# A change to a kernel

A Trainium2 kernel in raw Bass. Each change is traced through the code before it is run; then its result is given, and at the end why.

## The inputs

From the reference program:

~~~python
D_MODEL = 2048
BATCH = 1
SEQ = 256
DEPTH = 2
CHUNK = 64
Q_BLOCK = 128
N_A = DEPTH // 2
N_B = DEPTH - N_A
CONV_E = D_MODEL
CONV_WIDTH = 31
DIFF_HEADS = 8
DIFF_HEAD_DIM = 128
DIFF_QK = DIFF_HEADS * 2 * DIFF_HEAD_DIM
DIFF_V = DIFF_HEADS * 2 * DIFF_HEAD_DIM
EPS = 1e-6
DEPTH_2 = 1
SB_HEADS = 8
SB_HEAD_DIM = 128
SB_WIDTH = SB_HEADS * SB_HEAD_DIM
MLA_HEADS = 8
MLA_NOPE_DIM = 128
MLA_ROPE_DIM = 64
MLA_QK_DIM = MLA_NOPE_DIM + MLA_ROPE_DIM
MLA_V_DIM = 128
MLA_WIDTH = MLA_HEADS * MLA_V_DIM
Q_LORA_RANK = 512
KV_LORA_RANK = 256
ROPE_THETA = 10000.0
D_MIX = SB_WIDTH + MLA_WIDTH
IN_SPLITS = (SB_WIDTH, SB_WIDTH, SB_WIDTH, SB_WIDTH,
             Q_LORA_RANK, KV_LORA_RANK, MLA_ROPE_DIM, MLA_WIDTH)
D_IN = sum(IN_SPLITS)
_drawn_inputs = setup_inputs
def setup_inputs(seed=0):
    out = dict(first_inputs(seed))
    for name, value in second_inputs(seed + 1).items():
        if name != "x":
            out[name + "_2"] = value
    return out
def setup_inputs(seed=0):
    import zlib
    import numpy as np
    out = dict(_drawn_inputs(seed))
    spreads = {}
    factors = {'a_norm_g': 3.519,
     'a_ln_g': 4.238,
     'a_ln_b': 4.827,
     'kv_norm_g': 4.303,
     'k_norm_g': 5.376,
     'b_norm_g': 4.44,
     'b_q_norm_g': 5.962,
     'b_lambda': 4.225,
     'b_subln_g': 21.717,
     'q_norm_w_2': 30.462,
     'kv_norm_w_2': 19.667,
     'pre_norm_w_2': 2.962,
     'post_norm_w_2': 49.4}
    for name, (base, spread) in spreads.items():
        noise = np.random.default_rng([zlib.crc32(name.encode()), seed]).standard_normal(out[name].shape)
        drawn = base * np.exp(spread * noise) if base else spread * noise
        out[name] = __import__('jax').numpy.asarray(drawn.astype(out[name].dtype))
    for name, factor in factors.items():
        out[name] = (out[name] * factor).astype(out[name].dtype)
    return out
~~~

## The kernel

This version passes the check below. Parts that the changes do not touch are left out, as marked.

~~~python
import math
import numpy as np
import concourse.bass as bass
from concourse import mybir
from contextlib import ExitStack
F32 = mybir.dt.float32
F32R = mybir.dt.float32r
ACT = mybir.ActivationFunctionType
ALU = mybir.AluOpType
AX = mybir.AxisListType
P = 128
SEQ = 256
TT = SEQ // P
D = 2048
KT = D // P
NC = 512
TAPS = 31
PAD = TAPS - 1
EPS = 1e-6
DH = 128
ROT = 64
HEADS = 8
LAM_INIT = 0.8 - 0.6 * math.exp(-0.3 * (2 - 1))
MASKED = -2.0 ** 100
ROPE_THETA = 10000.0
UP = list(range(KT))
CHUNKS = []
# ... lines 28 to 43 left out
C_Z, C_OUT, C_K, C_V, C_Q, C_ZB, C_OUTB = 8, 12, 16, 20, 24, 28, 32
C_CQ, C_CKV, C_QR, C_QN, C_KN, C_VN, C_SBQ, C_SBK, C_SBV, C_MG, C_SG, C_OUT2 = 36, 37, 38, 39, 41, 43, 45, 47, 49, 51, 53, 55
TURNED = set(range(C_QN, C_VN))
BY_HEADS = {C_QR: (DH + ROT, ROT)}
BY_HEADS.update({c: (DH + ROT, DH) for c in range(C_QN, C_KN)})
BY_HEADS.update({c: (2 * DH, DH) for c in range(C_KN, C_SBQ)})
NCH = len(CHUNKS)
SEVEN = [dict(c=C_V + 2, which="A", quads=(0, 2, 4, 6), kept=0), dict(c=C_Q, which="B", quads=(3, 5), kept=1)]
# ... lines 52 to 58 left out
IN_SEVEN = {c: n for n, g in enumerate(SEVEN) for c in (g["c"], g["c"] + 1)}
UNITS = [(c, i) for c in range(NCH) for i in range(len(CHUNKS[c][3]) // 2)]
for first in (C_OUT, C_OUTB):
# ... lines 62 to 71 left out
DONE = [max(u for u, (c, _) in enumerate(UNITS) if c == n) + 1 for n in range(NCH)]
JUST_DONE = {u: c for c, u in enumerate(DONE)}
FIRST = [next(u for u, (c, _) in enumerate(UNITS) if c == n) for n in range(NCH)] + [len(UNITS)]
NU = len(UNITS)
for g in SEVEN:
    g["units"] = [UNITS.index((g["c"], i)) for i in g["quads"]]
SEVEN_AT = {u: n for n, u in enumerate(u for g in SEVEN for u in g["units"])}
BY_PARTS = [n for n, g in enumerate(SEVEN) for _ in g["quads"]]
KEEP_PAIRS = [max(len(g["quads"]) for g in SEVEN if g["kept"] == n) for n in range(2)]
KEEP_AT = [FIRST[C_V + 2] - 8, FIRST[C_Q] - 1]
HALF_SPLIT = {u + 1 for u in SEVEN_AT}
RAW, RAW_WIDE, PARTS = 4, 6, 3
WIDE_FROM, WIDE_TO = 0, 100
RAW_SLOT = [u % (RAW_WIDE if WIDE_FROM <= u < WIDE_TO else RAW) for u in range(NU)]
LOADS = [2 if c in BY_HEADS else 1 for c, _ in UNITS]
RAW_LOADED = [16 * sum(LOADS[v] for v in range(u + 1) if RAW_SLOT[v] == RAW_SLOT[u]) for u in range(NU)]
RAW_PREV = [max([v for v in range(max(0, u - 8), u) if RAW_SLOT[v] == RAW_SLOT[u]], default=None) for u in range(NU)]
AHEAD = PARTS - 1
LAST = FIRST[NCH - 1]
KEPT = [LAST + s for s in range(4, 8)]
PARTS_WIDE, WIDE_SPLIT = 5, range(15, 105)
PART_SLOT = [u % (PARTS_WIDE if u in WIDE_SPLIT else PARTS) for u in range(NU)]
PART_PREV = [max([v for v in range(max(0, u - 10), u) if PART_SLOT[v] == PART_SLOT[u]], default=None) for u in range(NU)]
SPLIT_AT = [v - AHEAD - min((max(v - WIDE_SPLIT[PARTS - 1], 0) + 1) // 2, PARTS_WIDE - PARTS) * (v in WIDE_SPLIT) for v in range(NU + PARTS_WIDE)]
def splits_at(u):
    if u > LAST:
        return {1: [LAST + 3, LAST + 4], 2: [LAST + 5, LAST + 6], 3: [LAST + 7]}.get(u - LAST, [])
    return [v for v in range(u + AHEAD, u + PARTS_WIDE) if SPLIT_AT[v] == u]
CONV_FROM = [19, 35, 51, 67]
POOL_FROM, POOL_TO = 18, 92
LO_BY_POOL = [POOL_FROM <= u < POOL_TO for u in range(NU)]
LO_READY = [("w_lo_pool" if LO_BY_POOL[u] else "w_lo_ready", LO_BY_POOL[:u + 1].count(LO_BY_POOL[u])) for u in range(NU)]
PAIRS, SUMS, ADDENDS = [6, 6, 6, 7], 5, 3
PAIR_FROM = [sum(PAIRS[:j]) for j in range(5)]
SOLO_TAPS, PAIR_TAPS = [], []
# ... lines 107 to 111 left out
CONV_TO = 92
ACT_LEAD, DVE_LEAD, PAIR_LAG = -15, 30, 5
PE_ROOM = {u: 27 + 9 * (u % 16 == 3) + 9 * (u in (40, 56, 72, 88)) for u in range(16, CONV_TO + 4)}
ACT_ELSE = {u: 10 + {0: 12, 4: 10, 8: 12}.get(u % 16, 0) for u in range(16, CONV_TO)}
DVE_ELSE = {u: (0 if LO_BY_POOL[u + AHEAD] else 12) + {0: 12, 9: 12}.get(u % 16, 0) for u in range(16, CONV_TO)}
CONV_OPS = {u: [] for u in range(CONV_FROM[0], CONV_TO)}
PAIRS_AT = {u: [] for u in range(CONV_FROM[0], CONV_TO)}
STATS_AT = []
# ... lines 120 to 152 left out
MOMENTS_AT = STATS_AT[3]
NORM_AT = [MOMENTS_AT + at for at in (2, 3, 9, 12)]
Z_EVAC_AT = [73, 80, 89, 96]
Z_AT = [93, 96, 101, 103]
ROPE_AT = FIRST[C_V] + 6
STAGED = {(m, j): [FIRST[c0 + j + 1] + at for at in (0, 1, 3)] for m, c0 in (("k", C_K), ("q", C_Q)) for j in range(4)}
STAGED["q", 0] = [FIRST[C_Q + 2] + at for at in (0, 1, 3)]
STAGED["q", 1] = [FIRST[C_Q + 2] + at for at in (4, 5, 7)]
DIFF_FROM, DIFF_STEP = FIRST[C_ZB] - 9, 5
MLA_FROM, MLA_STEP = FIRST[C_SBQ] + 3, 5
SB_FROM, SB_STEP = FIRST[C_MG], 4
Z2_AT = [FIRST[C_ZB] + at for at in (10, 20, 25, 32)]
GATE_AT = [FIRST[C_ZB] + at for at in (11, 12, 21, 22, 26, 27, 33, 35)]
OG_AT = [FIRST[C_ZB] + at for at in (14, 24, 29, 37)]
QU_AT = [FIRST[C_QN + 1] + 1, FIRST[C_KN]]
CKV_AT = FIRST[C_QR] + 3
HG_AT = {"mg": [FIRST[C_MG + 1] + 5, FIRST[C_SG] + 5], "sg": [FIRST[C_SG + 1] + 5, FIRST[C_OUT2] + 4]}
EVENTS = [(f"x{j}", "direct") for j in range(8)] + [(f"y{j}", "copy") for j in range(4)]
# ... lines 171 to 178 left out
X_AT = [None, None, 3, 4, 6, 7, 8, 9]
X_LOAD_AT = [None, 2, 4, 5, 7, 8, 9, 10]
HALVED = 3
ROWS_LOAD_AT = (8, 9, 10, 11)
N_SMALL, SMALL_AT = 3, 4
SQUARES_AT = (9, 11)
WARM = 11
T_EVENTS = [(n, k) for n, k in EVENTS if k not in ("kept", "direct")]
T_NO = {n: i for i, (n, _) in enumerate(T_EVENTS)}
LO_NO = {n: i for i, n in enumerate([n for n, k in EVENTS if k != "copy"])}
MUL_NO = {n: i for i, n in enumerate([n for n, k in EVENTS if k == "mul"])}
COPY_NO = {n: i for i, n in enumerate([n for n, k in EVENTS if k == "copy"])}
RS = [("x", 2), ("ln", 2), ("x1", 2)] + [(f"k{j}", 8) for j in range(4)] + [(f"q{j}", 8) for j in range(3)]
RS += [("o0", 2), ("q3", 8)] + [(f"o{h}", 2) for h in range(1, HEADS)] + [("x2", 2), ("cq", 2), ("ckv", 2)]
RS_NO = {n: i for i, (n, _) in enumerate(RS)}
SS_NO = {n: i for i, n in enumerate([n for n, _ in RS if n not in ("x", "ln")])}
BY_DVE = set(range(C_OUT, C_V)) | set(range(C_Q, C_ZB)) | set(range(C_OUTB, C_CQ)) | set(range(C_OUT2, NCH))
ROWS = {}
# ... lines 197 to 200 left out
NROWS = sum(k for _, k in ROWS.values())
PI_A = 6.28125
PI_B = float(np.float32(np.round((2 * math.pi - PI_A) * 2 ** 20) / 2 ** 20))
PI_C = 2 * math.pi - PI_A - PI_B
ROUND = 12582912.0
PI_LOW = 3.1415925
SEMS = """x0_loaded x1_loaded x2_loaded x3_loaded x4_loaded x5_loaded x6_loaded x7_loaded w_first_loaded x_rows_loaded columns_loaded rows_loaded post_gain_loaded out_stored
# ... lines 208 to 222 left out
def hybrid_program(nc, t, out):
    with ExitStack() as ctx:
        def sb(name, shape, dt=F32):
            return ctx.enter_context(nc.sbuf_tensor(name, shape, dt))
        S = {n: ctx.enter_context(nc.semaphore(n)) for n in SEMS}
        with nc.sbuf_tensor("x_res_r", [P, TT, D], F32R) as x_res_r:
            pass
        x_res = sb("x_res", [P, TT, D])
        with nc.sbuf_tensor("tap_products", [P, SUMS + ADDENDS, 4, SEQ], F32) as tap_products:
# ... lines 232 to 234 left out
        with nc.sbuf_tensor("room_a", [P, KT * SEQ], F32) as room_a:
# ... lines 236 to 238 left out
        with nc.sbuf_tensor("w_raw", [P, RAW_WIDE, 2 * NC], F32) as w_raw:
            pass
        sb("w_raw_room", [P, RAW, 2 * NC])
        with nc.sbuf_tensor("heads_out_r", [P, 4, TT, 2 * DH], F32R) as heads_out_r:
# ... lines 243 to 246 left out
        with nc.sbuf_tensor("stage_r", [P, 2, TT, NC], F32R) as stage_r:
            pass
        stage = sb("stage", [P, 2, TT, NC])
        with nc.sbuf_tensor("work_r", [P, 2, 384], F32R) as work_r:
            pass
        work = sb("work", [P, 2, 384])
        with nc.sbuf_tensor("probs_r", [P, 384], F32R) as probs_r:
# ... lines 254 to 258 left out
        after = sb("after", [P, P], F32R)
        ones = sb("ones", [P, P])
        neg_ones = sb("neg_ones", [P, P], F32R)
        with nc.sbuf_tensor("keep", [P, 2, 384], F32R) as keep:
# ... lines 263 to 266 left out
        with nc.sbuf_tensor("conv_room", [P, KT * (PAD + 2 * SEQ + TAPS) + 2 * SEQ + 4 * P], F32):
            with nc.sbuf_tensor("w_more", [P, 4, 2 * NC], F32R) as w_more:
                pass
        with nc.sbuf_tensor("aux_r", [P, 14592], F32R) as aux_r:
            pass
        aux = sb("aux", [P, 14592])
        PS = ctx.enter_context(nc.psum_tensor("PS", [P, 8, NC], F32))
        def view(at, *shape):
            n = int(np.prod(shape))
            a = aux[:, at:at + n]
            if len(shape) == 3:
                return a.rearrange("p (a b c) -> p a b c", a=shape[0], b=shape[1])
            return a.rearrange("p (a b) -> p a b", a=shape[0]) if len(shape) == 2 else a
# ... lines 280 to 303 left out
        def small(n):
            cursor[0] += n
            return st[:, cursor[0] - n:cursor[0]]
# ... lines 307 to 325 left out
        def rows_of(room, at, step, n, w):
            return room[:, at:at + n * step].rearrange("p (a b) -> p a b", a=n)[:, :, 0:w]
        def in_pairs(a, b):
            return [(a[0], b[0]), (a[0], b[1]), (a[1], b[0])]
        d_probs_lo = aux_r[:, 3 * KT * SEQ + 4 * SEQ:3 * KT * SEQ + 4 * SEQ + 384]
        def d_v_hi(h):
            return rows_of(aux_r, 3 * KT * SEQ + 2 * SEQ * (h % 2), SEQ, TT, SEQ)
        def d_v(room, h):
            return room[:, 2 * KT * SEQ:3 * KT * SEQ].rearrange("p (t n) -> p t n", t=TT)[:, :, 256 * h:256 * h + 256]
        def gain(name, i):
            r, _ = ROWS[name]
            return gains[:, r + i:r + i + 1]
        def act_hi(which, k):
            return hi[which][:, k, :]
        def chunk_bank(c, tok, w=None):
            return PS[:, 2 * (c % 2) + tok, 0:(w or CHUNKS[c][2])]
        def w_view(ring, slot, w):
            return ring[:, slot, 0:2 * w].rearrange("p (k n) -> p k n", k=2)
        def split_slot(u):
            w = CHUNKS[UNITS[u][0]][2]
            if u in KEPT:
                m = KEPT.index(u)
                return (hi["B"].rearrange("p k s -> p (k s)")[:, 2 * w * m:2 * w * (m + 1)],
                        lo["B"].rearrange("p k s -> p (k s)")[:, 2 * w * m:2 * w * (m + 1)])
            n = PART_SLOT[u]
            if n < PARTS:
                return w_hi[:, n, 0:2 * w], w_lo[:, n, 0:2 * w]
            return tuple(w_more[:, 2 * (n - PARTS) + i, :] for i in range(2))
        def bank_pair(i):
            return PS[:, 4 + i, :].rearrange("p (c s) -> p c s", c=2)
        def seven_acts(n):
            return aux[:, KT * SEQ:KT * SEQ + 512 * n].rearrange("p (k t n) -> p k t n", k=2 * n, t=TT)
        def seven_acts_hi(n):
            return aux_r[:, KT * SEQ:KT * SEQ + 512 * n].rearrange("p (m q n) -> p m q n", m=4, q=n)
        def seven_sums(room, n):
            return room[:, KT * SEQ + 2048:KT * SEQ + 2048 + 512 * n].rearrange("p (m q n) -> p m q n", m=4, q=n)
        def sum_room(n, half, all_r):
            if n % 2:
                return (aux_r if all_r else aux)[:, (3 * KT * SEQ + half * 2 * NC):(3 * KT * SEQ + (half + 1) * 2 * NC)]
            if SEVEN[BY_PARTS[n]]["c"] >= C_Q:
                room = hi["A"].rearrange("p k s -> p (k s)") if all_r else room_a
                return room[:, half * 2 * NC:(half + 1) * 2 * NC]
            return (aux_r if all_r else aux)[:, 2 * KT * SEQ:3 * KT * SEQ].rearrange("p (t n) -> p t n", t=TT)\
                [:, half, 2 * NC:4 * NC]
        def sum_pair(n, half):
            return sum_room(n, half, False)
        def sum_pair_lo(n, half):
            return sum_room(n, half, True)
        def sum_pair_hi(n, half):
            if n % 2:
                return heads_out_r[:, 2 * half:2 * half + 2, :, :].rearrange("p a b c -> p (a b c)")
            return stage_r[:, half, :, :].rearrange("p a b -> p (a b)")
        def joined(c, tok):
            if c < C_Q:
                return vals[:, tok, (c - C_V) * NC:(c - C_V + 1) * NC]
            return room_a[:, 2048 + (c - C_Q) * NC + 2 * tok * NC:2048 + (c - C_Q + 1) * NC + 2 * tok * NC]
        def chunk_source(c, tok):
            return joined(c, tok) if c in IN_SEVEN else chunk_bank(c, tok)
        def source_done(eng, c):
            if c in IN_SEVEN:
                eng.wait_ge(S["sevens_joined"], joins(c))
            else:
                chunk_done(eng, c)
        def sb_weight(h):
            return junk[:, 384 * (h % 2):384 * (h % 2) + 384]
        def tap_sums(i, n=1):
            return PS[:, 6 + i // 2, i % 2 * SEQ:(i % 2 + n) * SEQ]
        def pair_products(n, i):
            return tap_products[:, SUMS + n % ADDENDS if i else n % SUMS, :, :]
        def pair_summed(eng, n):
            eng.wait_ge(S[f"pair{n % SUMS}_summed"], 16 * (n // SUMS + 1))
        def chunk_done(eng, c):
            eng.wait_ge(S["units_done"], DONE[c])
        def transposed(eng, name):
            eng.wait_ge(S["t_full"], T_NO[name] + 1)
# ... lines 401 to 403 left out
            def load_x(j):
                sp.dma_start(x_t[:, 2 * j:2 * j + 2, :], t["x_t"][:, 2 * j:2 * j + 2, :]).then_inc(S[f"x{j}_loaded"], 16)
            n_rows = [0]
            def load_rows(dst, src):
                n_rows[0] += 16
                sp.dma_start(dst, src).then_inc(S["rows_loaded"], 16)
# ... lines 410 to 496 left out
        def _(act):
            n_chain = [0]
            def link(ins):
                n_chain[0] += 1
                ins.then_inc(S["act_chain"], 1)
                act.wait_ge(S["act_chain"], n_chain[0])
            EXP_LN, SILU, SIGMOID = "natural_log_exp_and_others", "silu_and_others", "sigmoid_and_others"
            table = [None]
            def want(name):
                if table[0] != name:
                    nc.scalar.preload_act_table_set(name)
                    table[0] = name
# ... lines 509 to 533 left out
            def hi_parts(name, which, k0, gain_name, tiles=range(4), src=None):
                if src is None:
                    src = lambda i: bank_pair(i // 2)[:, i % 2, :]
                    transposed(act, name)
                else:
                    act.wait_ge(S[f"{name}_loaded"], 16)
                for i in tiles:
                    g = gain(gain_name, k0 + i)
                    ins = nc.scalar.activation(act_hi(which, k0 + i), src(i), ACT.Copy, scale=g)
                    if i % 2:
                        ins.then_inc(S["t_hi_ready"], 1)
            def guess(name):
                want(EXP_LN)
                act.wait_ge(S["var_ready"], RS_NO[name] + 1)
                link(nc.scalar.activation(root[name]["ln"], root[name]["v"], ACT.Ln))
                nc.scalar.activation(root[name]["y"], root[name]["ln"], ACT.Exp, scale=-0.5)\
                    .then_inc(S["guess_ready"], 1)
            def squares_of_rows(name, tok):
                ins = nc.scalar.activation(junk, x_res[:, tok, :], ACT.Square,
                                           accum_out=root[name]["ss"][:, tok:tok + 1])
                if tok == 0:
                    link(ins)
                else:
                    ins.then_inc(S["sumsq_ready"], 1)
            def squares_of_chunk(c, w, name, scale):
                for tok in range(TT):
                    ins = nc.scalar.activation(work[:, :, :].rearrange("p a b -> p (a b)")[:, 0:w],
                                               chunk_bank(c, tok, w), ACT.Square,
                                               scale=scale[:, tok:tok + 1],
                                               accum_out=root[name]["ss"][:, tok:tok + 1])
                    if tok == 0:
                        link(ins)
                ins.then_inc(S["sumsq_ready"], 1)
# ... lines 567 to 581 left out
            def evacuate(c, dst, func, scale, w=None, last=True):
                if func in (ACT.Silu, ACT.Sigmoid):
                    want(SILU if func == ACT.Silu else SIGMOID)
                chunk_done(act, c)
                for tok in range(TT):
                    ins = nc.scalar.activation(dst(tok), chunk_bank(c, tok, w), func,
                                               scale=1.0 if scale is None else scale[:, tok:tok + 1])
                if last:
                    ins.then_inc(S["chunk_read_act"], 1)
                return ins
            def copy_pairs(name, dst, scale, n=2):
                transposed(act, name)
                for i in range(n):
                    ins = nc.scalar.activation(dst(i), bank_pair(i), ACT.Copy, scale=scale)
                ins.then_inc(S["t_copied"], 1)
            def stage_at(i):
                return lambda tok: stage[:, i, tok, :]
            def z_stage(j):
                return stage_at(j) if j < 2 else lambda tok: z_late[:, 2 * (j - 2) + tok, :]
            r_x, r_x1, r_x2 = root["x"]["r"], root["x1"]["r"], root["x2"]["r"]
            want(EXP_LN)
            def x_parts(j):
                hi_parts(f"x{j}", "A", 2 * j, "a_norm_g", tiles=range(2), src=lambda i: x_t[:, 2 * j + i, :])
# ... lines 605 to 607 left out
            for u, (c, s) in enumerate(UNITS):
# ... lines 609 to 633 left out
                for g in SEVEN:
                    if u == g["units"][-1] + 2:
                        act.wait_ge(S["units_done"], u)
                        nc.scalar.activation(joined(g["c"], 0), PS[:, 4, :], ACT.Copy).then_inc(S["sevens_first"], 1)
                for v in splits_at(u):
                    split(v)
                if u + 2 in SEVEN_AT:
                    n = SEVEN_AT[u + 2]
                    for half in range(2):
                        act.wait_ge(S["sums_made"], 2 * n + half + 1)
                        nc.scalar.activation(sum_pair_hi(n, half), sum_pair(n, half), ACT.Copy)\
                            .then_inc(S["sums_hi"], 1)
# ... lines 646 to 687 left out
                if done < C_Z and done % 2:
                    j = done // 2
                    if j:
                        transposed(act, f"y{j - 1}")
                    ins = evacuate(done, lambda tok: chunk_bank(done, tok), ACT.Sigmoid, r_x, last=False)
                    ins.then_inc(S["sig_ready"], 1)
                if s == 3 and 2 <= c <= C_Z and c % 2 == 0:
# ... lines 695 to 757 left out
                for m, c0, j, dst, scale in ([("k", C_K, j, k_t, 1.0) for j in range(4)]
# ... lines 759 to 774 left out
                    if u == STAGED[m, j][2]:
                        copy_pairs(f"{m}{j}", lambda i: dst[:, 4 * j + 2 * i:4 * j + 2 * i + 2, :], scale)
                if s == 0 and C_V < c <= C_V + 4 and c - 1 not in IN_SEVEN:
                    j = c - C_V - 1
                    evacuate(c - 1, lambda tok: vals[:, tok, j * NC:(j + 1) * NC], ACT.Copy, r_x1)
# ... lines 780 to 855 left out
                if u == FIRST[C_QN]:
                    chunk_done(act, C_QR)
                    for tok in range(TT):
                        ins = nc.scalar.activation(qu_stage[:, tok, :], chunk_bank(C_QR, tok), ACT.Copy)
                    ins.then_inc(S["chunk_read_act"], 1)
                if u == CKV_AT:
# ... lines 862 to 877 left out
                if s == 0 and c - 1 in TURNED:
# ... lines 879 to 881 left out
                    for i in range(2):
                        at = 4 * (j % 2) + 2 * i
                        ins = nc.scalar.activation(dst[:, at:at + 2, :],
                                                   chunk_bank(c - 1, i).rearrange("p (h n) -> p h n", h=2), ACT.Copy,
                                                   scale=scale)
                    ins.then_inc(S["chunk_read_act"], 1)
# ... lines 888 to 965 left out
        def _(dve):
            n_chain = [0]
            V = nc.vector
            V.memset(ones[:, :], 1.0).then_inc(S["ones_ready"], 1)
            def note(ins):
                n_chain[0] += 1
                ins.then_inc(S["dve_chain"], 1)
                return n_chain[0]
            def link(ins):
                dve.wait_ge(S["dve_chain"], note(ins))
            def split(u):
                if u >= NU or LO_BY_POOL[u]:
# ... lines 978 to 994 left out
            def differences(u):
                n, at = SEVEN_AT[u], RAW_SLOT[u]
                assert RAW_SLOT[u + 1] == at + 1
                for v in (u, u + 1):
                    dve.wait_ge(S[f"w{RAW_SLOT[v]}_loaded"], RAW_LOADED[v])
                if n >= 2:
                    dve.wait_ge(S["units_done"], [v for v in SEVEN_AT][n - 2] + 2)
                b21, b22 = w_raw[:, at, NC:2 * NC], w_raw[:, at + 1, NC:2 * NC]
                t1_t3 = sum_pair(n, 0).rearrange("p (m n) -> p m n", m=2)
                t2, t4 = (sum_pair(n, 1)[:, m * NC:(m + 1) * NC] for m in range(2))
                V.tensor_tensor(t1_t3, w_raw[:, at + 1, :].rearrange("p (m n) -> p m n", m=2),
                                w_raw[:, at:at + 2, 0:NC], ALU.subtract).then_inc(S["sums_made"], 1)
                dve.wait_ge(S["sums_made"], 2 * n + 1)
                link(V.tensor_tensor(t2, b22, t1_t3[:, 0, :], ALU.subtract))
                V.tensor_tensor(t4, b21, t2, ALU.subtract).then_inc(S["sums_made"], 1)
            def differences_lo(u, half):
                n = SEVEN_AT[u]
                dve.wait_ge(S["sums_hi"], 2 * n + half + 1)
                V.tensor_tensor(sum_pair_lo(n, half), sum_pair(n, half),
                                sum_pair_hi(n, half).bitcast(F32), ALU.subtract).then_inc(S["sums_lo"], 1)
            def seven_of_acts(n, step):
                m, which = KEEP_PAIRS[n], "AB"[n]
                a, sums_of = seven_acts(m), seven_sums(aux, m)
                a11, a12, a21, a22 = a[:, 0::2, 0, :], a[:, 1::2, 0, :], a[:, 0::2, 1, :], a[:, 1::2, 1, :]
                s1, s2, s3, s4 = (sums_of[:, i, :, :] for i in range(4))
                if step == 0 and n:
                    V.tensor_tensor(a.rearrange("p k t n -> p k (t n)"), hi[which][:, 0:2 * m, :].bitcast(F32),
                                    lo[which][:, 0:2 * m, :].bitcast(F32), ALU.add).then_inc(S["sevens_whole"], 1)
                if step == 1:
                    dve.wait_ge(S["sevens_whole"], n + 1)
                    link(V.tensor_tensor(s1, a21, a22, ALU.add))
                    V.tensor_tensor(s3, a11, a21, ALU.subtract)
                if step == 2:
                    link(V.tensor_tensor(s2, s1, a11, ALU.subtract))
                    V.tensor_tensor(s4, a12, s2, ALU.subtract).then_inc(S["sevens_acts"], 1)
                if step == 4:
                    dve.wait_ge(S["sevens_acts_hi"], n + 1)
                    V.tensor_tensor(seven_sums(aux_r, m), sums_of, seven_acts_hi(m).bitcast(F32), ALU.subtract)\
                        .then_inc(S["sevens_acts_lo"], 1)
            def join_sevens(n, g, part):
                c11, c12, c21, c22 = (joined(g["c"] + half, tok) for tok in range(TT) for half in range(2))
                if part == 0:
                    dve.wait_ge(S["sevens_first"], n + 1)
                    link(V.tensor_tensor(c12, PS[:, 5, :], c11, ALU.add))
                    note(V.tensor_tensor(c21, PS[:, 6, :], c12, ALU.add))
                else:
                    dve.wait_ge(S["dve_chain"], n_chain[0])
                    V.tensor_tensor(c22, PS[:, 7, :], c21, ALU.add)
                    note(V.tensor_tensor(c12, PS[:, 7, :], c12, ALU.add))
            def finish_sevens(c):
                chunk_done(dve, c)
                dve.wait_ge(S["dve_chain"], n_chain[0])
                for tok in range(TT):
                    ins = V.tensor_tensor(joined(c, tok), chunk_bank(c, tok), joined(c, tok), ALU.add)
                ins.then_inc(S["sevens_joined"], 1)
            n_hi = [0]
            def hi_bank():
                n_hi[0] += 1
                dve.wait_ge(S["t_hi_ready"], n_hi[0])
            def lo_parts(which, k0, g, tiles=range(4), done="lo_ready", src=None):
                src = src or (lambda i: bank_pair(i // 2)[:, i % 2, :])
                for i in tiles:
                    if i % 2 == 0 or len(tiles) == 1:
                        hi_bank()
                    ins = V.scalar_tensor_tensor(lo[which][:, k0 + i, :], src(i), g(i),
                                                 hi[which][:, k0 + i, :].bitcast(F32), ALU.mult, ALU.subtract)
                ins.then_inc(S[done], 1)
            def gated_parts(name, src, k_src, which, k0, gate_ready):
                transposed(dve, name)
                gate_ready()
                for i in range(2):
                    a = src[:, k_src + 2 * i:k_src + 2 * i + 2, :]
                    V.tensor_tensor(a, bank_pair(i), a, ALU.mult).then_inc(S["t_multiplied"], 1)
                for i in range(2):
                    hi_bank()
                    ins = V.tensor_tensor(lo[which][:, k0 + 2 * i:k0 + 2 * i + 2, :],
                                          src[:, k_src + 2 * i:k_src + 2 * i + 2, :],
                                          hi[which][:, k0 + 2 * i:k0 + 2 * i + 2, :].bitcast(F32), ALU.subtract)
                ins.then_inc(S["lo_ready"], 1)
            def variance(name, scale, wait=True):
                if wait:
                    dve.wait_ge(S["sumsq_ready"], SS_NO[name] + 1)
                V.tensor_scalar(root[name]["v"], root[name]["ss"], scale, EPS, ALU.mult, ALU.add)\
                    .then_inc(S["var_ready"], 1)
            def refine(name):
                r = root[name]
                dve.wait_ge(S["guess_ready"], RS_NO[name] + 1)
                link(V.tensor_tensor(r["t"], r["y"], r["y"], ALU.mult))
                link(V.tensor_tensor(r["t"], r["t"], r["v"], ALU.mult))
                link(V.tensor_scalar(r["t"], r["t"], -0.5, 1.5, ALU.mult, ALU.add))
                return V.tensor_tensor(r["r"], r["y"], r["t"], ALU.mult)
            def add_residual(c, name):
                chunk_done(dve, c)
                j = (c - C_OUT) % 4
                for tok in range(TT):
                    a = x_res[:, tok, j * NC:(j + 1) * NC]
                    ins = V.tensor_tensor(a, chunk_bank(c, tok), a, ALU.add)
                ins.then_inc(S[name], 1)
            def gain_of(name, k0):
                return lambda i: gain(name, k0 + i)
            def lambda_and_angles():
# ... lines 1096 to 1102 left out
                for tok in range(TT):
                    n = note(V.tensor_scalar(rope[:, 1, tok, :], rope[:, 7, 0, :], pos_f[:, tok:tok + 1], None,
                                             ALU.mult))
                dve.wait_ge(S["dve_chain"], n)
# ... lines 1107 to 1114 left out
            def derived_gains():
                link(V.tensor_tensor(qk_gain, gain("k_norm_g", 0), gain("b_q_norm_g", 0), ALU.mult))
                link(V.tensor_scalar(qk_gain, qk_gain, float(DH ** -0.5), None, ALU.mult))
                r_sub = ROWS["b_subln_g"][0]
                note(V.tensor_scalar(sub_gain, gains[:, r_sub:r_sub + 2], 1.0 - LAM_INIT, None, ALU.mult))
            def lambda_and_cosines():
                dve.wait_ge(S["lam_exp"], 1)
                link(V.tensor_tensor(neg_lam, lam_exps[:, 1:2], lam_exps[:, 0:1], ALU.subtract))
                note(V.tensor_scalar(neg_lam, neg_lam, -LAM_INIT, None, ALU.add))
                dve.wait_ge(S["sines_ready"], 1)
                link(V.tensor_tensor(rope[:, 3, :, :], rope[:, 3, :, :], rope[:, 3, :, :], ALU.mult))
                link(V.tensor_scalar(rope[:, 3, :, :], rope[:, 3, :, :], -2.0, 1.0, ALU.mult, ALU.add))
            def x_parts(j):
                lo_parts("A", 2 * j, gain_of("a_norm_g", 2 * j), tiles=range(2), src=lambda i: x_t[:, 2 * j + i, :])
# ... lines 1129 to 1143 left out
            def convolve(u):
                for j, kind, tap, i in CONV_OPS[u]:
                    k = 4 * j + i
                    if kind == "first":
                        if i == 0:
                            dve.wait_ge(S["t_copied"], COPY_NO[f"y{j}"] + 1)
# ... lines 1150 to 1176 left out
                    else:
                        tap_done[k] = "dve_chain", note(ins)
                        if kind == "add":
                            tap_done[k + 1] = tap_done[k]
            def variance_of_heads(j, m):
                name = f"{m}{j}"
                dve.wait_ge(S["sumsq_ready"], SS_NO[name] + 1)
                for tok in range(TT):
                    n = note(V.tensor_reduce(root[name]["ss"][:, 4 * tok:4 * tok + 4],
                                             stage[:, j % 2, tok, :].rearrange("p (h d) -> p h d", h=4),
                                             AX.X, ALU.add))
                dve.wait_ge(S["dve_chain"], n)
                variance(name, 1.0 / DH, wait=False)
            def scale_heads(c, j, m):
                name = f"{m}{j}"
                link(refine(name))
                for tok in range(TT):
                    n = note(V.tensor_scalar(k_scale[name][:, 4 * tok:4 * tok + 4],
                                             root[name]["r"][:, 4 * tok:4 * tok + 4],
                                             r_x1[:, tok:tok + 1], None, ALU.mult))
# ... lines 1197 to 1202 left out
            def mask_strict(a):
                a = a.rearrange("p (b n) -> p b n", n=P)[:, 0:3:2, :]
                return V.tensor_tensor(a, a, strict[:, :].unsqueeze(1).to_broadcast([P, 2, P]), ALU.mult)
            def rotate(a, heads, tmp):
                x1, x2 = a[:, :, :, 0:32], a[:, :, :, 32:64]
                shape = [P, TT, heads, 32]
                co = cos_t.unsqueeze(2).to_broadcast(shape)
                si = sin_t.unsqueeze(2).to_broadcast(shape)
                t1, t2 = tmp
                note(V.tensor_tensor(t1, x1, si, ALU.mult))
                link(V.tensor_tensor(t2, x2, si, ALU.mult))
                note(V.tensor_tensor(x1, x1, co, ALU.mult))
                link(V.tensor_tensor(x2, x2, co, ALU.mult))
                note(V.tensor_tensor(x1, x1, t2, ALU.subtract))
                return V.tensor_tensor(x2, x2, t1, ALU.add)
            for u, (c, s) in enumerate(UNITS):
                h, b = divmod(u - DIFF_FROM, DIFF_STEP)
                if 0 <= h < HEADS:
# ... lines 1221 to 1227 left out
                    if b == 2:
# ... lines 1229 to 1231 left out
                        for tok, (f, e) in enumerate(((0, 128), (128, 384))):
                            n = note(V.tensor_scalar(work[:, 1, f:e], work[:, 1, f:e], neg_r[:, tok:tok + 1],
                                                     None, ALU.mult))
                        dve.wait_ge(S["dve_chain"], n)
# ... lines 1236 to 1258 left out
                        dve.wait_ge(S["m_exp"], h + 1)
                        link(V.reciprocal(recips[:, 0:2], sums[:, 0:2]))
                        for tok, (f, e) in enumerate(((0, 128), (128, 384))):
                            ins = V.tensor_scalar(work[:, m, f:e], work[:, m, f:e], recips[:, tok:tok + 1],
                                                  None, ALU.mult)
                        ins.then_inc(S["m_probs"], 1)
                h, b = divmod(u - SB_FROM, SB_STEP)
                if 0 <= h < HEADS:
                    z = PS[:, 6, 0:384]
                    if b == 1:
                        dve.wait_ge(S["s_soft"], h + 1)
                        link(V.scalar_tensor_tensor(work[:, 1, :], z, 0.0, work[:, 0, :], ALU.max, ALU.add))
                        mask_strict(work[:, 1, :]).then_inc(S["s_keep"], 1)
                        V.scalar_tensor_tensor(probs_t[:, :], z, 0.0, work[:, 0, :], ALU.min, ALU.subtract)\
                            .then_inc(S["s_log"], 1)
                        dve.wait_ge(S["s_keep_hi"], h + 1)
                        V.tensor_tensor(keep_lo, work[:, 1, :], keep_hi.bitcast(F32), ALU.subtract)\
                            .then_inc(S["s_keep_lo"], 1)
                if u in X_AT:
                    x_parts(X_AT.index(u))
                for n, g in enumerate(SEVEN):
                    if u == g["units"][-1] + 2:
                        join_sevens(n, g, 0)
                if JUST_DONE.get(u) in IN_SEVEN:
                    finish_sevens(JUST_DONE[u])
                for v in splits_at(u):
                    split(v)
                for n in range(2):
                    seven_of_acts(n, u - KEEP_AT[n])
                for n, g in enumerate(SEVEN):
                    if u == g["units"][-1] + 2:
                        join_sevens(n, g, 1)
                if u + 3 in SEVEN_AT:
                    differences(u + 3)
                if u + 2 in SEVEN_AT:
                    differences_lo(u + 2, 0)
                if u + 1 in SEVEN_AT:
                    differences_lo(u + 1, 1)
                if u == SQUARES_AT[1]:
                    dve.wait_ge(S["x_squared"], 2)
                    variance("x", 1.0 / D, wait=False)
                    refine("x").then_inc(S["x_scale_ready"], 1)
                if u == ROPE_AT:
                    lambda_and_angles()
                if u == ROPE_AT + 1:
                    derived_gains()
                if u == ROPE_AT + 5:
                    lambda_and_cosines()
                if s == 0 and 2 <= c <= C_Z and c % 2 == 0:
                    j = c // 2 - 1
                    dve.wait_ge(S["sig_ready"], j + 1)
                    for tok in range(TT):
                        ins = V.tensor_tensor(stage[:, 1, tok, :], stage[:, 0, tok, :], chunk_bank(c - 1, tok), ALU.mult)
                    ins.then_inc(S["y_ready"], 1)
                if u in CONV_OPS:
                    convolve(u)
                for j in range(4):
                    if u == STATS_AT[j]:
                        for tok in range(TT):
                            dve.wait_ge(S["stats_full"], 2 * j + tok + 1)
                            g = 4 * tok + j
                            ins = V.bn_stats(bn[:, 6 * g:6 * g + 6], PS[:, 4 + tok, :])
                            ins.then_inc(S["stats_read"], 1)
                if u == MOMENTS_AT:
                    dve.wait_ge(S["stats_read"], 8)
                    for tok in range(TT):
                        n = note(V.bn_aggr(mv[:, 2 * tok:2 * tok + 2], bn[:, 24 * tok:24 * tok + 24]))
                    dve.wait_ge(S["dve_chain"], n)
                    V.tensor_scalar(root["ln"]["v"], mv[:, 1:4:2], 1.0, EPS, ALU.mult, ALU.add)\
# ... lines 1328 to 1381 left out
                if 0 <= h < HEADS and b == 2:
                    refined[h] = note(refine(f"o{h}"))
                if u in GATE_AT:
                    h = GATE_AT.index(u)
# ... lines 1386 to 1453 left out
                if s == 0 and c > C_OUT2:
                    scale_output(nc, S, dve, c - 1, c - C_OUT2 - 1, chunk_bank, yw, post_gain)
            def post_scale(tok):
                r = post[tok]
                dve.wait_ge(S["y_squared"], 7 + tok)
                n = note(V.tensor_scalar(r["v"], y_sums[:, 4 * tok + 3:4 * tok + 4], -0.5 / D,
                                         half_mean[:, tok:tok + 1], ALU.mult, ALU.add))
                V.tensor_tensor(yw[:, tok, 3 * NC:4 * NC], chunk_bank(NCH - 1, tok),
                                post_gain[:, 3 * NC:4 * NC], ALU.mult).then_inc(S["last_scaled"], 1)
                dve.wait_ge(S["dve_chain"], n)
                dve.wait_ge(S["post_guess"], tok + 1)
                link(V.scalar_tensor_tensor(r["t"], r["v"], r["y"], r["y"], ALU.mult, ALU.mult))
                link(V.scalar_tensor_tensor(r["r"], r["t"], 1.5, r["y"], ALU.add, ALU.mult))
            def final(tok, j):
                a = yw[:, tok, j * NC:(j + 1) * NC]
                V.scalar_tensor_tensor(a, a, post[tok]["r"], x_res[:, tok, j * NC:(j + 1) * NC], ALU.mult, ALU.add)\
                    .then_inc(S["final_ready"], 1)
# ... lines 1471 to 1479 left out
        def _(pe):
            T = nc.tensor
            def t_free(name):
                n = T_NO[name]
                if n == 0:
                    return
                prev, kind = T_EVENTS[n - 1]
                if kind == "copy":
                    pe.wait_ge(S["t_copied"], COPY_NO[prev] + 1)
                elif kind == "mul":
                    pe.wait_ge(S["t_multiplied"], 2 * MUL_NO[prev] + 2)
                else:
                    pe.wait_ge(S["lo_ready"], LO_NO[prev] + 1)
            def turn(out, src):
                return T.transpose(out.bitcast(F32R), src, ident_r[:, :])
            def transpose_chunk(name, src, tiles=range(4)):
                t_free(name)
                for i in tiles:
                    for tok in range(TT):
                        at = (i % 2) * SEQ + tok * P
                        ins = turn(PS[:, 4 + i // 2, at:at + P], src(tok, i))
                ins.then_inc(S["t_full"], 1)
            pieces = [(0, P, 0), (P, 3 * P, P)]
            def scores(bank, pairs):
                for f, e, q0 in pieces:
                    for i, (q, k) in enumerate(pairs):
                        ins = T.matmul(PS[:, bank, f:e], q[:, q0:q0 + P], k[:, 0:e - f],
                                       start=f == 0 and i == 0,
                                       stop=f == P and i == len(pairs) - 1)
                return ins
            def staged(buf):
                return lambda tok, i: stage_r[:, buf, tok, i * P:(i + 1) * P]
            def rows(j):
                return lambda tok, i: x_res_r[:, tok, j * NC + i * P:j * NC + (i + 1) * P]
# ... lines 1514 to 1535 left out
            def products(u, toks=range(TT)):
                c, i = UNITS[u]
                _, _, w, kts, which, k_first = CHUNKS[c]
                if i == 0 and c >= 2:
                    if c - 2 in IN_SEVEN:
                        pe.wait_ge(S["sevens_joined"], joins(c - 2))
                    elif c - 2 in BY_DVE:
# ... lines 1543 to 1547 left out
                pe.wait_ge(S["lo_ready"], LO_NO[source[c, kts[2 * i + 1]]] + 1)
                first, last = i == 0, i == len(kts) // 2 - 1
                opens_last = False
                if c in IN_SEVEN:
                    g = SEVEN[IN_SEVEN[c]]
                    opens_last = c == g["c"] + 1 and i == min(n for n in range(8) if n not in g["quads"])
                name_lo, n_lo = LO_READY[u]
                pe.wait_ge(S[name_lo], n_lo)
                wh, wl = (part.rearrange("p (k n) -> p k n", k=2) for part in split_slot(u))
                for kk in range(2):
                    k = k_first + kts[2 * i + kk]
                    for tok in toks:
                        ah = hi[which][:, k, tok * P:(tok + 1) * P]
                        al = lo[which][:, k, tok * P:(tok + 1) * P]
                        bank = chunk_bank(c, tok)
                        T.matmul(bank, ah, wh[:, kk, :], start=(first or opens_last and tok == 1) and kk == 0, stop=False)
                        T.matmul(bank, ah, wl[:, kk, :], start=False, stop=False)
                        ins = T.matmul(bank, al, wh[:, kk, :], start=False, stop=last and kk == 1)
# ... lines 1566 to 1569 left out
            def seven_products(u):
                c, i = UNITS[u]
                g = SEVEN[IN_SEVEN[c]]
                second = c - g["c"]
                n, q = SEVEN_AT[u - second], g["quads"].index(i)
                kts, which = CHUNKS[c][3], g["which"]
                opens, closes = q == 0, q == len(g["quads"]) - 1
                def act_parts(kk, tok):
                    k = kts[2 * i + kk]
                    return [part[which][:, k, tok * P:(tok + 1) * P] for part in (hi, lo)]
                def act_sums(m):
                    pairs = KEEP_PAIRS[g["kept"]]
                    return [part[:, m - 1, q, :] for part in (seven_acts_hi(pairs), seven_sums(aux_r, pairs))]
                def weight_parts(kk):
                    return [part[:, kk * NC:(kk + 1) * NC] for part in split_slot(u)]
                def weight_sums(half, m):
                    return [part[:, m * NC:(m + 1) * NC] for part in (sum_pair_hi(n, half), sum_pair_lo(n, half))]
                def one(bank, a, b, start, stop=False):
                    T.matmul(PS[:, bank, :], a[0], b[0], start=start, stop=False)
                    T.matmul(PS[:, bank, :], a[0], b[1], start=False, stop=False)
                    return T.matmul(PS[:, bank, :], a[1], b[0], start=False, stop=stop)
                def third():
                    v = u + 1 - second
                    name_lo, n_lo = LO_READY[v]
                    pe.wait_ge(S[name_lo], n_lo)
                    return one(2, act_sums(4), [part[:, NC:2 * NC] for part in split_slot(v)], i == 0)
# ... lines 1596 to 1619 left out
            def turned_products(u):
# ... lines 1621 to 1627 left out
                for kk in range(2):
                    k = k_first + kts[2 * i + kk]
                    first, last = i == 0 and kk == 0, i == len(kts) // 2 - 1 and kk == 1
                    for h in range(4):
                        bank = chunk_bank(c, h // 2)[:, h % 2 * SEQ:(h % 2 + 1) * SEQ]
                        wh_h, wl_h = (part[:, kk, h * DH:(h + 1) * DH] for part in (wh, wl))
                        T.matmul(bank, wh_h, hi[which][:, k, :], start=first and h % 2 == 0, stop=False)
                        T.matmul(bank, wh_h, lo[which][:, k, :], start=False, stop=False)
                        ins = T.matmul(bank, wl_h, hi[which][:, k, :], start=False, stop=last and h % 2 == 1)
                ins.then_inc(S["units_done"], 1)
            def first_products(u):
                c, i = UNITS[u]
                wh, wl = w_view(w_hi, u, NC), w_view(w_lo, u, NC)
                for kk in range(2):
# ... lines 1642 to 1652 left out
                    for tok in range(TT):
                        T.matmul(chunk_bank(c, tok), ah[tok], wh[:, kk, :], start=k == 0, stop=False)
                    if k == 0 and u == 0:
                        pe.wait_ge(S["x_first_lo"], 1)
                    else:
                        pe.wait_ge(S["lo_ready"], LO_NO[source[c, k]] + 1)
                    for tok in range(TT):
                        T.matmul(chunk_bank(c, tok), al[tok], wh[:, kk, :], start=False, stop=False)
                    if kk == 0:
                        pe.wait_ge(S["w_half_lo"], u + 1)
# ... lines 1663 to 1842 left out
B_CHUNKS = {1, 3, 5, 7}
def joins(c):
    n = IN_SEVEN[c]
    return 2 * n + c - SEVEN[n]["c"] + 1
def acts_up_to(c):
    return sum(1 for n in range(c + 1) if n not in BY_DVE and n not in B_CHUNKS)
def dve_reads(c):
    if C_OUT <= c < C_K:
        return "x1_ready", c - C_OUT + 1
    if C_OUTB <= c < C_CQ:
        return "x2_ready", c - C_OUTB + 1
    if c >= C_OUT2:
        return "y_scaled", c - C_OUT2 + 1
    return "chunk_read_dve", c - C_K + 1 if c < C_V else c - C_Q + 5
def scale_output(nc, S, dve, c, j, chunk_bank, yw, post_gain):
    if j == 0:
        dve.wait_ge(S["post_gain_loaded"], 16)
    for tok in range(TT):
        dve.wait_ge(S["y_squared"], 2 * j + tok + 1)
        ins = nc.vector.tensor_tensor(yw[:, tok, j * NC:(j + 1) * NC], chunk_bank(c, tok),
                                      post_gain[:, j * NC:(j + 1) * NC], ALU.mult)
    ins.then_inc(S["y_scaled"], 1)
_INS = ["x", "a_norm_g", "a_w_in", "a_dw_w", "a_dw_b", "a_ln_g", "a_ln_b", "a_w_out", "kv_norm_g", "w_kv",
# ... lines 1866 to 1868 left out
def kernel(**inputs):
# ... lines 1870 to 1875 left out
    for name in _INS:
# ... lines 1877 to 1880 left out
        tensors[name] = nc.dram_tensor(f"in_{name}", a.shape, _mybir.dt.from_np(a.dtype),
# ... lines 1882 to 1887 left out
    for name, a in laid.items():
        arrays[f"in_{name}"] = a = _np.ascontiguousarray(a)
        tensors[name] = nc.dram_tensor(f"in_{name}", a.shape, _mybir.dt.from_np(a.dtype),
                                       kind="ExternalInput").ap()
    out = nc.dram_tensor("out_y", (1, SEQ, D), _mybir.dt.float32, kind="ExternalOutput").ap()
# ... lines 1893 to 1896 left out
~~~

## The check

Each version is built for the chip and then run in the instruction-level simulator with its race detector on. The run must end, and the outputs must be finite and agree with the reference within bounds. A version can fail by a data race, a semaphore race, a deadlock, NaN or inf, wrong values, a read of memory that it has not written, or a refusal by the build. The simulator fills memory that was never written with NaN and refuses most reads of bytes that still belong to an earlier tile.

## Change 1, to the kernel above

~~~diff
--- before.py
+++ after.py
@@ -1286,7 +1286,7 @@
                 for n in range(2):
                     seven_of_acts(n, u - KEEP_AT[n])
                 for n, g in enumerate(SEVEN):
-                    if u == g["units"][-1] + 2:
+                    if u == g["units"][-1] + 3:
                         join_sevens(n, g, 1)
                 if u + 3 in SEVEN_AT:
                     differences(u + 3)
~~~

### Trace

1. The single hunk moves `join_sevens(n, g, 1)` in the DVE loop from iteration `g["units"][-1] + 2` to `+ 3`. It touches PSUM bank 7, the SBUF blocks `joined(c, tok)` of both chunks of a group, and `dve_chain`. `join_sevens(n, g, 0)` stays at `+ 2`, and `finish_sevens` stays at `JUST_DONE`.

2. What part 1 does. The generator gives c11 = `joined(c, 0)`, c12 = `joined(c+1, 0)`, c21 = `joined(c, 1)`, c22 = `joined(c+1, 1)`. Part 0 writes c12 = bank 5 + c11 and c21 = bank 6 + c12. Part 1 waits on `dve_chain`, then writes c22 = bank 7 + c21 and c12 = bank 7 + c12. So part 1 needs c21 as part 0 left it.

3. Who else writes c21? `finish_sevens(c)` does, with `V.tensor_tensor(joined(c, tok), chunk_bank(c, tok), joined(c, tok), ALU.add)` for tok 0 and 1. Its last instruction increments `sevens_joined`, not `dve_chain`. The order of `finish_sevens` and part 1 therefore matters, and inside one iteration `finish_sevens` stands above part 1.

4. At which iteration is `finish_sevens(c)`? `DONE[c]` is the index of the last unit of c plus one. The reordering of UNITS is left out, so its order is inferred from printed constraints. Chunks with 16 tiles have 8 units, which puts `FIRST[C_V + 2]` near 22*8 = 176. `differences` asserts `RAW_SLOT[u + 1] == at + 1`; past `WIDE_TO` = 100 the slot is u % 4, so no seven unit may sit at 3 mod 4.

5. Trial order 0, 0', 1, 2, 2' with the second chunk's other quads later: quad 2 would be at 179, slot 3, and the assert would fail. Fully paired order 0, 0', 1, 1', ..., 7, 7' gives quads 0, 2, 4, 6 at 176, 180, 184, 188, all slot 0; group 1 has quads 3 and 5 at 198 and 202, slot 2. Both are legal. An order that bunches the seven pairs together is legal for the assert too, but then spreading the positions as (0, 2, 4, 6), while `seven_acts` uses tiles 0 to 7 contiguously, would have little purpose. The paired order is the likely one.

6. Run group 0 under it. `g["units"][-1]` = 188, units 188 and 189 are quad 6, unit 190 is (c, 7), unit 191 is (c+1, 7). `DONE[c]` = 191 and `DONE[c+1]` = 192. Before: part 0 and part 1 at 190, finish(c) at 191, finish(c+1) at 192. After: part 0 at 190, finish(c) at 191, then part 1 also at 191, below it.

7. Is the new c21 access ordered? finish(c) waits `dve_chain` for part 0, then rewrites c21 and signals `sevens_joined`. Part 1 waits `dve_chain` at `n_chain[0]`, a count that finish(c) did not raise; any links in between would cover only themselves. `seven_of_acts(1, 0)` at 191 increments `sevens_whole` without waiting. `split` is partly left out, but the printed lines contain no DVE wait on `sevens_joined` between them. The Trainium skill's VectorE page says the DRAIN does not make a same-engine read after write safe, so queue order does not close this.

8. Value consequence: even if ordered, c22 would take bank 7 + (c21 + bank 1 of c), so chunk c+1 at token tile 1 gains an extra product. That would be finite and wrong, after the race.

9. Group 1: last = 202, part 1 moves from 204 to 205, while `DONE[c]` comes later. finish(c) stays behind part 1, so this group keeps its order.

10. Is bank 7 overwritten in the extra iteration? Transposes use banks 4 and 5 through `bank_pair`; the head stages start at `FIRST[C_ZB] - 9`, well past 205; convolution ends at 92. Nothing printed reaches bank 7 here.

11. Could the delay deadlock? Part 1 waits only on DVE's own chain, whose increments are already issued. At 191 the `chunk_done` wait needs 191 units, and it was at that iteration before. No cycle appears.

12. Weighing: in group 0 finish(c) very probably comes ahead of part 1, giving an unordered write and read of c21 on VectorE, with wrong values behind it. The uncertainty is the unprinted unit order; a bunched order would leave finish(c) later and the move harmless. The forecast is a data race reported first.

Verdict before the run: it fails with a data race (chance of passing: 22 in 100).

### Result

The version failed with a data race.

~~~text
RaceCondition: Single-core race (core 0)
READ(aux) without proper synchronization with prior op WRITE(aux) which is DVE instruction #678, but this READ is only synchronized with DVE instructions through #675.
Prior Instruction I-4994 : DVE TensorTensor out=[dt.float32@aux_set+11264:[[14592, 128], [1, 512]]] in=[dt.float32@PS_set+512:[[4096, 128], [1, 512]], dt.float32@aux_set+11264:[[14592, 128], [1, 512]]] op=AluOpType.add  update:S[sevens_joined]++1
Current Instruction I-4999 : DVE TensorTensor wait:S[dve_chain]>=389 out=[dt.float32@aux_set+11776:[[14592, 128], [1, 512]]] in=[dt.float32@PS_set+3584:[[4096, 128], [1, 512]], dt.float32@aux_set+11264:[[14592, 128], [1, 512]]] op=AluOpType.add 
~~~

## Trying a fix

Steps 6 and 7 found it: I-4994, with PS_set+512 (bank 1) and `sevens_joined`, is `finish_sevens(c)` rewriting c21 at aux+11264; I-4999, with bank 7 and `dve_chain`>=389, is part 1 reading it. Part 1 has to precede the finish within the iteration.

~~~diff
--- before.py
+++ after.py
@@ -1280,4 +1280,7 @@
                     if u == g["units"][-1] + 2:
                         join_sevens(n, g, 0)
+                for n, g in enumerate(SEVEN):
+                    if u == g["units"][-1] + 3:
+                        join_sevens(n, g, 1)
                 if JUST_DONE.get(u) in IN_SEVEN:
                     finish_sevens(JUST_DONE[u])
@@ -1286,7 +1289,4 @@
                 for n in range(2):
                     seven_of_acts(n, u - KEEP_AT[n])
-                for n, g in enumerate(SEVEN):
-                    if u == g["units"][-1] + 3:
-                        join_sevens(n, g, 1)
                 if u + 3 in SEVEN_AT:
                     differences(u + 3)
~~~

Part 1 stays at + 3 but reads c21 before `finish_sevens(c)` adds bank 1 to it. The finish then waits on `dve_chain` through part 1's last `note`, so the reverse overlap is ordered too, and `sevens_joined` again covers the read of bank 7. No wait or count is added, and `chunk_done` keeps its place before the splits. What remains is a left-out reuse of bank 7 or of the joined blocks during the extra iteration, which looks unlikely. Chance of passing: 90 in 100.

The patched version passed the check.

The pass confirms that part 1 can stay at `+ 3` once it stands ahead of `finish_sevens`; the patched version was not run on a chip. This cures the fault and keeps the partial sum right. It gives up part 1's place behind `splits_at(u)` and `seven_of_acts`, also for group 1, whose order step 9 inferred to be sound. That nothing left out reuses bank 7 was a guess, which the pass bears out.

## Why change 1 failed

The deciding rule is that a wait covers the compute instructions that its semaphore has counted and, on the same engine, the compute instructions before them. Here `finish_sevens` counts its write in `sevens_joined`, and that write comes after the last instruction that part 1's `dve_chain` wait counts. The VectorE page of the Trainium skill agrees that DRAIN does not make a same-engine read after write safe. Before the change part 1 ran one iteration earlier, ahead of `finish_sevens`, and its wait covered part 0's noted write. A chip would be harmed even with perfect ordering: c22 would also receive chunk c's bank 1 product, by the code's arithmetic (not run).

The trace in hindsight. The forecast was right. Steps 6 and 7 decided it. Step 7 errs in "any links in between would cover only themselves": the message counts synchronization "through #675", so a wait on a later DVE instruction would cover #678 too; none stood between. Steps 4 to 6 rested on the left-out order of UNITS and a guess at pairing; the message confirms that `finish_sevens` ran first for group 0, though not the unit numbers. Group 1's place in step 9 is not shown by the failing run, which stopped earlier. The second fault, step 8's extra product in c22, is absent from the patched version, since part 1 reads c21 before bank 1 is added to it.

To carry over. When a step of an in-place chain is moved within a loop, list every other writer of its inputs whose order against it has changed. Check both that a wait (on the earlier one or on a later compute instruction of its engine) or, on one engine, an explicit drain orders the two, and that the value read is still the intended partial sum.
